# A change to a kernel

A Trainium2 kernel in raw Bass. Each change is traced through the code before it is run; then its result is given, and at the end why.

## The inputs

From the reference program:

~~~python
D_MODEL = 1024
BATCH = 1
SEQ = 512
DEPTH = 1
D_A = 512
HEAD_DIM_A = 128
N_HEADS_A = D_A // HEAD_DIM_A
CHUNK_A = 64
N_HEADS_B = 8
HEAD_DIM_B = 64
D_B = N_HEADS_B * HEAD_DIM_B
IDX_HEADS = 8
IDX_DIM = 64
TOPK_MAX = 256
Q_BLOCK = 128
N_BUCKETS = 32
MAX_DISTANCE = 128
ALPHA = (2 * DEPTH) ** 0.25
BETA = (8 * DEPTH) ** -0.25
LN_EPS = 1e-5
RMS_EPS = 1e-6
SPLITS = [D_A, D_A, D_A, D_A, D_B, D_B, D_B, D_B, IDX_HEADS * IDX_DIM, IDX_DIM, IDX_HEADS, D_MODEL, D_MODEL]
N_IN = sum(SPLITS)
kernel_name = "hgrn2_dsa_gated_hybrid_deepnorm"
_drawn_inputs = setup_inputs
def setup_inputs(seed: int = 0) -> dict:
    key = jax.random.key(seed)
    ks = jax.random.split(key, 12)
    f32 = jnp.float32
    x = jax.random.normal(ks[0], (BATCH, SEQ, D_MODEL), f32)
    w_in = jax.random.normal(ks[1], (DEPTH, D_MODEL, N_IN), f32) * D_MODEL ** -0.5
    b_in = jax.random.normal(ks[2], (DEPTH, N_IN), f32) * 0.02
    w_up_a = jax.random.normal(ks[3], (DEPTH, D_A, D_MODEL), f32) * (D_A ** -0.5) * BETA
    w_up_b = jax.random.normal(ks[4], (DEPTH, D_B, D_MODEL), f32) * (D_B ** -0.5) * BETA
    w_out = jax.random.normal(ks[5], (DEPTH, D_MODEL, D_MODEL), f32) * (D_MODEL ** -0.5) * BETA
    lb_logits = jax.random.normal(ks[6], (DEPTH, D_A), f32) * 0.5
    norm_a_g = 1.0 + 0.02 * jax.random.normal(ks[7], (DEPTH, D_A), f32)
    rel_bias = jax.random.normal(ks[8], (N_BUCKETS, N_HEADS_B), f32) * 0.5
    ln_g = 1.0 + 0.02 * jax.random.normal(ks[9], (DEPTH, D_MODEL), f32)
    ln_b = 0.02 * jax.random.normal(ks[10], (DEPTH, D_MODEL), f32)
    return {"x": x, "w_in": w_in, "b_in": b_in, "w_up_a": w_up_a, "w_up_b": w_up_b, "w_out": w_out,
            "lb_logits": lb_logits, "norm_a_g": norm_a_g, "rel_bias": rel_bias, "ln_g": ln_g, "ln_b": ln_b}
def setup_inputs(seed=0):
    import zlib
    import numpy as np
    out = dict(_drawn_inputs(seed))
    spreads = {}
    factors = {'b_in': 8.0,
     'w_up_b': 2.876,
     'norm_a_g': 8.0,
     'rel_bias': 8.0,
     'ln_g': 2.845,
     'ln_b': 2.92}
    for name, (base, spread) in spreads.items():
        noise = np.random.default_rng([zlib.crc32(name.encode()), seed]).standard_normal(out[name].shape)
        drawn = base * np.exp(spread * noise) if base else spread * noise
        out[name] = __import__('jax').numpy.asarray(drawn.astype(out[name].dtype))
    for name, factor in factors.items():
        out[name] = (out[name] * factor).astype(out[name].dtype)
    return out
~~~

## The kernel

This version passes the check below. Parts that the changes do not touch are left out, as marked.

~~~python
from contextlib import ExitStack
import numpy as np
import concourse.bass as bass
from concourse import mybir
F32 = mybir.dt.float32
F32R = mybir.dt.float32r
I32 = mybir.dt.int32
ALU = mybir.AluOpType
ACT = mybir.ActivationFunctionType
P = 128
D_MODEL, SEQ, DEPTH = 1024, 512, 1
D_A = D_B = 512
HEADS_A, HEADS_B, HEADS_I = 4, 8, 8
# ... lines 14 to 17 left out
KT = D_MODEL // P
TB = SEQ // P
UW = 256
# ... lines 21 to 28 left out
UNITS = ["kiwi", "qi0", "qi1", "zb0", "zb1", "za0", "za1", "qb0", "kb0", "vb0", "vb1", "qb1", "kb1",
         "ia0", "ia1", "fa0", "fa1", "qa0", "qa1", "ga0", "ga1", "ga2", "ga3",
         "gb0", "gb1", "up0", "gb2", "up1", "gb3", "up2", "up3"]
NMAIN = len(UNITS)
# ... lines 33 to 36 left out
WKI = 64 + HEADS_I
NPROJ = [sum(n != "kiwi" and not n.startswith("up") for n in UNITS[:u]) for u in range(NMAIN + 1)]
DOTS = [(b, h) for b in range(1, TB) for h in range(HEADS_I)]
ITEMS = [(b, 4 * g + h) for g in range(2) for b in range(TB) for h in range(4)]
GROUPS = [(g, b) for g in range(2) for b in range(TB)]
QK0 = len(DOTS)
TREE0 = QK0 + len(ITEMS)
# ... lines 44 to 50 stand in the diff
LO_FROM = {19: 73}
SLOTS = {8: 2, 9: 0, 10: 1, 11: 2, 12: 0, 13: 1, 14: 2, 17: 2}
Q_DOTS = 4 * 3
Q_ITEM = [39 + 2 * (i // 2) if i < 16 else 55 + 4 * ((i - 16) // 2) // 3 for i in range(len(ITEMS))]
Q_ATTEND = [Q_ITEM[4 * (i // 4) + 3] + (4 if i < 16 else 3) for i in range(len(ITEMS))]
Q_GROUP = [Q_ATTEND[4 * n + 3] + 1 for n in range(len(GROUPS))]
# ... lines 57 to 63 stand in the diff
FIRST = ((0, 1), (1, 2), (2, 4), (4, 6), (6, 8))
WARM = 8
DMA_SCRATCH, CONST_BYTES, ALIGNED = 4096, 128, 6144
FAR_COPIES = [sum(b >= 2 and h % 4 < 2 for b, h in ITEMS[:i + 1]) for i in range(len(ITEMS))]
# ... lines 68 to 73 left out
def hybrid_kernel(nc, x_t, x_tok, w_units, w_kiwi, b_cols, b_ia, b_vb, lb_cols, g_cols, rel_bias,
                  ln_g, ln_b, one_hot, ident, causal, tree_masks, out):
    with ExitStack() as ctx:
        def sb(name, shape, dt=F32, stack=ctx):
            return stack.enter_context(nc.sbuf_tensor(name, shape, dt))
        def sem(name):
            return ctx.enter_context(nc.semaphore(name))
        sb("align", [P, (ALIGNED - DMA_SCRATCH - CONST_BYTES) // 4])
        x_hi, x_lo = (sb(n, [P, KT, SEQ], F32R) for n in ("x_hi", "x_lo"))
        w_raw = sb("w_raw", [P, 2, KT * UW])
        w_parts, x_raw, gate_a, x_res = [], [], [], []
        for n in ("hi", "lo"):
# ... lines 86 to 95 left out
            sb(f"over_{n}", [P, 3 * KT * UW])
        w_hi, w_lo = w_parts
# ... lines 98 to 100 left out
        with ExitStack() as s:
            with ExitStack() as s2:
# ... lines 103 to 109 stand in the diff
            with ExitStack() as s2:
                relus = sb("relus", [P, 2, SEQ], stack=s2)
            q_lo_23 = sb("q_lo_23", [P, 2, SEQ], F32R, s)
            v_b = sb("v_b", [P, TB, D_B], stack=s)
            with ExitStack() as s2:
                kiwi_raw = sb("kiwi_raw", [P, KT, WKI], stack=s2)
                kiwi_hi, kiwi_lo = (sb(n, [P, KT, WKI], F32R, s2) for n in ("kiwi_hi", "kiwi_lo"))
# ... lines 117 to 124 left out
        with ExitStack() as s:
# ... lines 126 to 138 left out
            att = sb("att", [P, 2, TB, SEQ], stack=s)
            with ExitStack() as s2:
                sq_hi, sq_lo = (sb(n, [P, 2, SEQ], F32R, s2) for n in ("sq_hi", "sq_lo"))
            far = sb("far", [P, 4, 2, SEQ // 2], stack=s)
# ... lines 143 to 169 left out
        bias = sb("bias", [P, 2 * NMAIN])
# ... lines 171 to 177 left out
        prob_sum, prob_rcp = sb("prob_sum", [P, 4]), sb("prob_rcp", [P, 4])
        stats, aggr, rstd = sb("stats", [P, TB, 2, 6]), sb("aggr", [P, TB, 2]), sb("rstd", [P, TB, 2])
# ... lines 180 to 185 stand in the diff
        t5_row = nc.dram_tensor("t5_row", [HEADS_B, T5W], F32).ap()
# ... lines 187 to 193 stand in the diff
        k_hi_done, q_hi_done, wi_done, kiwi_out, k_twice = (
            sem(n) for n in ("k_hi_done", "q_hi_done", "wi_done", "kiwi_out", "k_twice"))
# ... lines 196 to 206 left out
        hi_done, lo_done, lo_dve = sem("hi_done"), sem("lo_done"), sem("lo_dve")
        part_done = sem("part_done")
        proj_out = [sem(f"proj_out{j}") for j in range(2)]
        log_full, log_out = sem("log_full"), [sem(f"log_out{j}") for j in range(2)]
        turn_full, turn_out = sem("turn_full"), [sem(f"turn_out{j}") for j in range(2)]
        pv_done, recur_done = sem("pv_done"), sem("recur_done")
# ... lines 213 to 219 left out
        reset_set, far_f_done, far_done = sem("reset_set"), sem("far_f_done"), sem("far_done")
        dist_end, dist_done = sem("dist_end"), sem("dist_done")
        att_zero, att_done = sem("att_zero"), sem("att_done")
        fac_done, qk_done = sem("fac_done"), sem("qk_done")
        sq_hi_done, sq_done, sq_lo_done = (sem(n) for n in ("sq_hi_done", "sq_done", "sq_lo_done"))
# ... lines 225 to 230 stand in the diff
        def unit_width(u):
            return WKI if u < NMAIN and UNITS[u] == "kiwi" else UW
        def raw(u):
            return kiwi_raw if u == 0 else w_raw[:, u % 2, :].rearrange("p (k n) -> p k n", k=KT)
        def slot(u):
            return SLOTS.get(u, (u + 1) % 2 if 8 < u < 17 else u % 2)
# ... lines 237 to 249 left out
        def wait_split_target(eng, u):
            if u == 8:
                for i in range(2):
                    wait_proj_out(eng, "zb1", i)
                return
            gb3, up2, up3 = (UNITS.index(n) for n in ("gb3", "up2", "up3"))
            last = {NMAIN: gb3, NMAIN + 1: gb3, NMAIN + 2: up2, NMAIN + 3: up3}.get(u)
            if last is None:
                last = max([v for v in range(1, u) if slot(v) == slot(u)], default=0)
            if last >= 1:
                eng.wait_ge(part_done, parts(JOINT.get(last, last), 1))
        def parts(u, i):
            return 2 * u + i if u > 1 else 1 + i if u else 3
# ... lines 263 to 279 stand in the diff
            return [j for j in range(len(FIRST)) if FIRST[j][0] == k]
        def wait_proj_out(eng, name, i):
            eng.wait_ge(proj_out[i], NPROJ[UNITS.index(name)] + 1)
        def wait_log_out(eng, idx):
            eng.wait_ge(log_out[idx % 2], idx // 2 + 1)
        def wait_turn_out(eng, idx):
            eng.wait_ge(turn_out[idx % 2], idx // 2 + 1)
        def wait_tree_out(eng, p):
            wait_log_out(eng, TREE0 + NTREE * (p + 1) - 2)
            wait_log_out(eng, TREE0 + NTREE * (p + 1) - 1)
        def wait_lvl_multiplied(eng, p, lv):
            eng.wait_ge(log_full, TREE0 + NTREE * p + TREE.index(("lv", lv)) + 1)
# ... lines 292 to 297 left out
        def rows(h):
            return slice(64 * (h % 2), 64 * (h % 2) + 64)
# ... lines 300 to 307 left out
        def queries(b):
            return slice(b * P, b * P + P)
        def wait_products(eng, p, lv):
            eng.wait_ge(qk_done, 11 * p + min(2 * lv, 11))
# ... lines 312 to 318 stand in the diff
            return tile.rearrange("p (n w) -> p n w", w=2 * h)
        def strided(base, dims):
            return bass.AP(base.tensor, base.offset, [list(base.ap[0])] + dims)
        def forget_tiles(p):
            return (dec_1, log_1) if p else (dec, k_c)
        def att_blocks(a):
            return strided(att[:, a, 0, 0:P], [[SEQ + P, TB], [1, P]])
# ... lines 326 to 329 left out
        def wait_dist(eng, p, lv):
            eng.wait_ge(dist_done, 6 * p + lv)
# ... lines 332 to 349 left out
        def _(sp):
            def load_half(u, a):
                c = slice(a * KT // 2 * UW, (a + 1) * KT // 2 * UW)
                sp.dma_start(w_raw[:, u % 2, c], w_units[u - 1][:, c]).then_inc(w_in[u % 2][a], 16)
            def both_halves(g):
                for i in range(2):
                    wait_proj_out(sp, f"qb{g}", i)
                    for h in (4 * g + 2 * i, 4 * g + 2 * i + 1):
                        for tile in (q_hi(h), q_lo(h)):
                            sp.dma_start(tile[rows(h + 1), :].bitcast(F32), tile[rows(h), :].bitcast(F32)).then_inc(q_twice[g][i], 16)
            for k in range(KT):
                sp.dma_start(x_tile(k), x_t[:, k, :]).then_inc(x_in[k], 16)
# ... lines 362 to 370 stand in the diff
            sp.dma_start(bias[:], b_cols).then_inc(early_in, 16)
            sp.dma_start(id_sb[:], ident).then_inc(early_in, 16)
            for u in range(3, NU):
                wait_lo(sp, u - 2, 4)
                if u == 21:
                    wait_lvl_multiplied(sp, 0, 4)
# ... lines 377 to 405 left out
        def _(pe):
# ... lines 407 to 410 left out
            def wait_piece(u, k):
                if k % 2 == 0:
                    wait_lo(pe, u, k // 2 + 1)
            def wait_bank(u, i):
                pe.wait_ge(proj_out[i], 1 if u == 3 else NPROJ[u])
            def quarter_f(u, i, j):
# ... lines 417 to 419 left out
                for k in range(4 * j, 4 * j + 4):
                    if i == 0:
                        wait_piece(u, k)
                    mm = split_product(proj_bank[i][:], w_hi[:, slot(u), k, c], w_lo[:, slot(u), k, c],
                                       x_hi[:, k, :], x_lo[:, k, :], k == 0, k == KT - 1)
                if j == 1:
                    mm.then_inc(part_done, 1)
            def opening():
                def queries_product(u, i, k):
# ... lines 429 to 447 stand in the diff
                def kiwi(k):
                    if k % 4 == 0:
                        pe.wait_ge(kiwi_hi_done, k // 4 + 1)
                    wait_piece(0, k)
                    return split_product(kiwi_bank[0:WKI, :], kiwi_hi[:, k, :], kiwi_lo[:, k, :],
                                         x_hi[:, k, :], x_lo[:, k, :], k == 0, k == KT - 1)
# ... lines 454 to 466 left out
            def quarter_joint(u, n):
# ... lines 468 to 470 left out
                dst, two = proj_bank[t % 2][:].rearrange("p (s n) -> p s n", s=2), slice(slot(u), slot(u) + 2)
                for k in range(4 * j, 4 * j + 4):
# ... lines 473 to 475 left out
                    mm = split_product(dst, x_hi[:, k, queries(t)], x_lo[:, k, queries(t)],
# ... lines 477 to 479 left out
            def turn_wi():
                pe.wait_ge(wi_done, 1)
                pe.wait_ge(early_in, 32)
                for t in range(TB):
                    mm = nc.tensor.transpose(turn_bank[0][:, t * HEADS_I:(t + 1) * HEADS_I], wi_t[:, queries(t)],
# ... lines 485 to 488 left out
            def quarter_up(u, i, j):
# ... lines 490 to 499 left out
                for k in range(4 * j, 4 * j + 4):
                    if i == 0:
                        wait_piece(u, k)
                    mm = split_product(up_bank[fill % 4][:], w_hi[:, slot(u), k, c], w_lo[:, slot(u), k, c],
                                       o_hi[:, k, :], o_lo[:, k, :], k % 4 == 0, k % 4 == 3)
                if j == 1:
                    mm.then_inc(part_done, 1)
            def log_slot(idx):
                if idx >= 2:
                    wait_log_out(pe, idx - 2)
# ... lines 510 to 525 stand in the diff
                if b == 0 and h % 2 == 0:
                    pe.wait_ge(q_twice[h // 4][h // 2 % 2], 16 * 4)
                    wait_proj_out(pe, f"kb{h // 4}", h // 2 % 2)
                n = (b + 1) * P
                nc.tensor.matmul(dst[:, 0:n], q_hi(h)[:, queries(b)], k_hl(h)[:, 0:n], start=True, stop=False)
                nc.tensor.matmul(dst[:, 0:n], q_lo(h)[:, queries(b)], k_hl(h)[:, 0:n],
                                 start=False, stop=True).then_inc(log_full, 1)
            def turn_probs(i):
# ... lines 534 to 537 left out
                for c in range(b + 1):
                    mm = nc.tensor.transpose(turn_bank[i % 2][:, queries(c)], prob[:, i % 4, queries(c)], id_sb[:])
                mm.then_inc(turn_full, 1)
            def attend(i):
# ... lines 542 to 549 left out
                for c in range(b + 1):
                    for e in range(2):
                        mm = nc.tensor.matmul(out_bank[n % 2][rows(e), queries(h % 4 // 2)],
# ... lines 553 to 557 left out
            def tree(p, n):
# ... lines 559 to 561 left out
                if kind == "diag":
# ... lines 563 to 565 left out
                    for a in range(2):
                        for t in range(TB):
                            c = (a * TB + t) * 32
                            for i in range(0, P, 32):
                                block = slice(t * P + i, t * P + i + 32)
                                mm = nc.tensor.matmul(dst[i:i + 32, c:c + 32], k_a[:, 2 * p + a, block],
                                                      q_a[:, 2 * p + a, block], start=True, stop=True)
                elif kind == "lv":
# ... lines 574 to 577 left out
                    for a in range(2):
                        for t in range(TB):
# ... lines 580 to 593 left out
                                    parts = [(key[:, 32 * i:32 * i + 32], query[:, 16 * i:16 * i + 16], 32 * i, 0)
                                             for i in range(4)]
# ... lines 596 to 618 stand in the diff
                for s in range(TB):
                    mm = nc.tensor.matmul(bank[:, s * P:SEQ], v_a[:, s, queries(h)], att[:, h % 2, s, s * P:SEQ],
                                          start=(s == 0), stop=(s == TB - 1), skip_group_check=True)
                mm.then_inc(recur_done, 1)
            def mean_square(h):
                i = len(ITEMS) + h
# ... lines 625 to 638 stand in the diff
                for i in items_at(q - 2):
# ... lines 640 to 645 stand in the diff
                    if q == Q_TREE[h // 2] + 9:
                        recur(h)
                    if q == Q_TREE[h // 2] + 10:
                        mean_square(h)
            pe.wait_ge(pool_set, 1)
            for n in range(WARM):
                nc.tensor.matmul(turn_bank[1][:, 0:P], ones_sb[:], ones_sb[:], start=True, stop=True)
# ... lines 653 to 663 left out
            for half in range(2):
                wait_lo(pe, NMAIN + 2 * half + 1, 4)
                for t in range(TB):
                    bank = y_bank[half][t]
# ... lines 668 to 673 left out
                    for k in range(KT):
# ... lines 675 to 677 left out
                        if half == 0:
                            mm = split_product(bank[:], *m, x_hi[:, k, :], x_lo[:, k, :], k == 0, k == KT - 1)
                        else:
                            mm = split_product(bank[:].rearrange("p (s n) -> p s n", s=2), *m,
                                               w_hi[:, 0:2, k, :], w_lo[:, 0:2, k, :], k == 0, k == KT - 1)
                    mm.then_inc(y_full, 1)
        @block.scalar
        def _(act):
            def round_tiles(u, k, done):
                nc.scalar.activation(split_target(u, kiwi_hi, x_hi, w_hi)[:, k, :], raw(u)[:, k, :],
                                     ACT.Copy).then_inc(done, 1)
            def split_first(j):
                act.wait_ge(first_in[j], 16)
# ... lines 691 to 697 stand in the diff
                    wait_split_target(act, u)
                round_tiles(u, slice(4 * a, 4 * a + 4), hi_done)
            def round_x(k):
                act.wait_ge(x_in[k], 16)
                nc.scalar.activation(x_hi[:, k, :], x_tile(k), ACT.Copy).then_inc(x_hi_done, 1)
            def leave_bank(u, i):
# ... lines 704 to 710 left out
                func, b_col = ACT.Identity, bias[:, c:c + 1]
                if kind == "ki":
                    nc.scalar.activation(k_hi2[0:64, :], kiwi_bank[0:64, :], ACT.Identity,
                                         bias=bias[0:64, c:c + 1]).then_inc(k_hi_done, 1)
                    nc.scalar.activation(wi_t, kiwi_bank[64:WKI, :], ACT.Identity,
# ... lines 716 to 724 stand in the diff
                        act.wait_ge(row_out, 16)
                    if name == "kb0" and i == 0:
                        act.wait_ge(t5_done, 2)
                    for h in (2 * tile, 2 * tile + 1):
                        nc.scalar.activation((q_hi if kind == "qb" else k_hl)(h)[rows(h), :], proj_bank[i][rows(h), :],
                                             ACT.Identity, bias=bias[rows(h), c:c + 1]).then_inc(qk_hi_done, 1)
                    return
                elif kind in ("zb", "za"):
                    n = 2 * (u - UNITS.index("zb0")) + i
                    if n == 0:
                        act.wait_ge(x_lo_done, KT)
                    nc.scalar.activation(gate_tiles(n, 1)[:, 0, :], proj_bank[i][:], ACT.Sigmoid, bias=b_col).then_inc(z_sig, 1)
                    return
                elif kind in ("fa", "qa"):
                    dst = (cum if kind == "fa" else q_a)[:, tile, :]
                    if name == "fa0" and i == 0:
                        act.wait_ge(pen_done, TB - 1)
                elif kind == "ga":
                    dst = gate_tiles(tile, 1)[:, 0, :]
# ... lines 744 to 746 left out
                else:
                    dst, func = g_b[:, tile % 4, :], ACT.Sigmoid
                    if tile == 0:
                        act.wait_ge(branch_a, HEADS_A)
                    elif tile >= 4:
                        act.wait_ge(mix_done, tile - 3)
                nc.scalar.activation(dst, proj_bank[i][:], func, bias=b_col).then_inc(proj_out[i], 1)
            def relu(i):
                b, h = DOTS[i]
                act.wait_ge(log_full, i + 1)
# ... lines 757 to 763 stand in the diff
                wait_log_out(act, QK0 + i)
                if i >= 4:
                    act.wait_ge(rcp_done, i // 2 - 1)
                n = (b + 1) * P
                nc.scalar.activation(prob[:, i % 4, 0:n], prob[:, i % 4, 0:n], ACT.Exp,
                                     bias=nmax[:, i % 4:i % 4 + 1], scale=-1.0,
# ... lines 770 to 823 left out
            def tree_copy(p, n):
# ... lines 825 to 829 left out
                bank = log_bank[idx % 2]
                if p:
                    act.wait_ge(recur_done, 2)
                else:
                    act.wait_ge(att_zero, 1)
                if kind == "lv" and m == 0:
                    for odd in range(2):
                        src = bank[64 * odd:64 * odd + 64, 0:4 * 64].rearrange("p (a t n) -> p a t n", a=2, t=TB // 2)
                        base = att[0:64, 0, odd, odd * P + 64:odd * P + P]
                        ins = nc.scalar.activation(strided(base, [[TB * SEQ, 2], [2 * (SEQ + P), TB // 2], [1, 64]]),
                                                   src, ACT.Copy)
                elif kind == "lv":
                    h = LEVELS[m]
                    for row, col in ((0, 0), (64, 32)):
                        keys = slice(row, row + h)
# ... lines 845 to 861 stand in the diff
                    act.wait_ge(att_zero, 1)
                for i in range(0, P, 32):
                    block = strided(att[i:i + 32, 0, 0, i:i + 32], [[TB * SEQ, 2], [SEQ + P, TB], [1, 32]])
                    nc.scalar.activation(block, att_d[i:i + 32], ACT.Copy).then_inc(att_done, 1)
            def squares(h):
                act.wait_ge(recur_done, h + 1)
                if h >= 2:
                    act.wait_ge(branch_a, h - 1)
                nc.scalar.activation(square[:, h % 2, :], out_bank[h % 2][:], ACT.Square).then_inc(sq_done, 1)
                nc.scalar.activation(sq_hi[:, h % 2, :], out_bank[h % 2][:], ACT.Square).then_inc(sq_hi_done, 1)
            def inverse_rms(h):
                i = len(ITEMS) + h
                act.wait_ge(turn_full, i + 1)
                nc.scalar.activation(square[:, h % 2, :], turn_bank[i % 2][:], ACT.Ln,
                                     bias=eps[:, 0:1]).then_inc(turn_out[i % 2], 1)
# ... lines 877 to 882 left out
            def side(q):
# ... lines 884 to 905 left out
                        tree_copy(p, n)
                for p in range(2):
# ... lines 908 to 913 stand in the diff
                for p in range(2):
                    if q == Q_TREE[p] + 8:
                        expand(p)
                for h in range(HEADS_A):
                    if q == Q_TREE[h // 2] + 9:
                        squares(h)
                    if q == Q_TREE[h // 2] + 10:
                        inverse_rms(h)
            nc.scalar.preload_act_table_set("sigmoid_and_others")
            for k in range(KT):
# ... lines 924 to 931 stand in the diff
            nc.scalar.activation(ones_r[:], ones_sb[:], ACT.Copy).then_inc(ones_done, 1)
            act.wait_ge(early_in, 32)
            for q in range(4 * NMAIN):
# ... lines 935 to 984 left out
        def _(dve):
# ... lines 986 to 1003 left out
            def turn_t5(h):
                dve.wait_ge(t5_in, 16)
                src = t5_turned[:, h:h + 4, 2 * P - 1:2 * P]
                nc.vector.tensor_copy(t5[:, h:h + 4, :], strided(src, [[2 * P, 4], [-1, 2 * P]])).then_inc(t5_done, 1)
            def leave_bank(u, i):
                name = UNITS[u]
                kind = name[:2]
                if name == "kiwi" and i == 0:
                    dve.wait_ge(k_hi_done, 1)
                    dve.wait_ge(wi_done, 1)
                    nc.vector.scalar_tensor_tensor(out=k_lo2[0:64, :], in0=kiwi_bank[0:64, :],
                                                   scalar=bias[0:64, 2 * u:2 * u + 1], in1=k_hi2[0:64, :].bitcast(F32),
                                                   op0=ALU.add, op1=ALU.subtract).then_inc(kiwi_out, 1)
                    dve.wait_ge(kiwi_out, 1)
                    nc.vector.tensor_copy(k_lo2[64:P, :], k_lo2[0:64, :]).then_inc(k_twice, 1)
# ... lines 1019 to 1030 stand in the diff
                    if name == "qb0" and i == 1:
                        dve.wait_ge(relu_used, len(DOTS))
                    for e in range(2):
                        h = 2 * tile + e
                        dve.wait_ge(qk_hi_done, hi_before + e + 1)
                        hi = (q_hi if kind == "qb" else k_hl)(h)[rows(h), :]
                        lo = q_lo(h)[rows(h), :] if kind == "qb" else k_hl(h)[rows(h + 1), :]
                        ins = nc.vector.scalar_tensor_tensor(out=lo, in0=proj_bank[i][rows(h), :],
                                                             scalar=bias[rows(h), c:c + 1], in1=hi.bitcast(F32),
                                                             op0=ALU.add, op1=ALU.subtract)
                    ins.then_inc(proj_out[i], 1)
# ... lines 1042 to 1185 left out
            def level_products(p, lv):
# ... lines 1187 to 1199 left out
                    return
                nc.vector.tensor_tensor(groups(k_c[:, ring, :], h)[:, :, 0:h], v[:, :, 0:h], k[:, :, 0:h],
# ... lines 1202 to 1208 stand in the diff
                dve.wait_ge(log_full, idx + 1)
                if kind == "diag":
                    if p:
                        dve.wait_ge(att_done, 4)
                    else:
                        dve.wait_ge(att_zero, 1)
                    mask = strided(masks_sb[:, 16 * (len(LEVELS) - 2):], [[0, 2 * TB], [1, 32]])
                    nc.vector.copy_predicated(att_d[:].rearrange("p a t n -> p (a t) n"), mask,
                                              strided(bank[:], [[32, 2 * TB], [1, 32]])).then_inc(log_out[idx % 2], 1)
                    return
                before = ("lv", m - 1) if m > 2 else ("diag", 0)
                wait_log_out(dve, TREE0 + NTREE * p + TREE.index(before))
# ... lines 1221 to 1224 left out
            def square_lo(h):
                dve.wait_ge(sq_done, h + 1)
                dve.wait_ge(sq_hi_done, h + 1)
                nc.vector.tensor_tensor(sq_lo[:, h % 2, :], square[:, h % 2, :], sq_hi[:, h % 2, :].bitcast(F32),
                                        ALU.subtract).then_inc(sq_lo_done, 1)
            def gate_branch_a(h):
# ... lines 1231 to 1234 left out
                root = square[:, h % 2, :]
                nc.vector.tensor_tensor(root, out_bank[h % 2][:], root, ALU.mult).then_inc(out_out[h % 2], 1)
# ... lines 1237 to 1247 stand in the diff
                done = lo_dve if u else kiwi_lo_done
                nc.vector.tensor_tensor(split_target(u, kiwi_lo, x_lo, w_lo)[:, k, :], raw(u)[:, k, :],
                                        split_target(u, kiwi_hi, x_hi, w_hi)[:, k, :].bitcast(F32),
                                        ALU.subtract).then_inc(done, 1)
# ... lines 1252 to 1362 left out
                if m is not None:
                    merge(m)
# ... lines 1365 to 1371 stand in the diff
                split_lo(0, j)
            dve.wait_ge(early_in, 32)
            for q in range(4 * NMAIN):
# ... lines 1375 to 1404 left out
        def _(pool):
# ... lines 1406 to 1439 left out
            def far_factors(p):
                pool.wait_ge(seg_decay, 5 * (p + 1))
                for n, (dst, x, y) in enumerate(((far_f[:, 2, :, 1:2], far_f[:, 2, :, 2:3], far_g[:, :, 2:3]),
# ... lines 1443 to 1447 left out
                    nc.gpsimd.tensor_tensor(dst, x, y, ALU.mult).then_inc(far_f_done, 1)
            def clear_att():
                pool.wait_ge(cum_done, 4)
                pool.wait_ge(k_done, 4)
                nc.gpsimd.memset(att_d[:], 0.0)
                for a in range(2):
# ... lines 1454 to 1460 stand in the diff
                                split_lo(u, piece)
                if q == Q_ITEM[0] - 1:
                    bias_and_penalty(0)
                    bias_and_penalty(1)
                for i in items_at(q):
                    if i + 2 < len(ITEMS):
# ... lines 1467 to 1502 left out
        kind = name[:2]
# ... lines 1504 to 1534 left out
~~~

## The check

Each version is built for the chip and then run in the instruction-level simulator with its race detector on. The run must end, and the outputs must be finite and agree with the reference within bounds. A version can fail by a data race, a semaphore race, a deadlock, NaN or inf, wrong values, a read of memory that it has not written, or a refusal by the build. The simulator fills memory that was never written with NaN and refuses most reads of bytes that still belong to an earlier tile. The race detector takes semaphore waits and drains, with what follows from them, as order. Queue order serves between TensorE's matmuls and transposes, except in the row-tile case below; on another engine it does not order a compute instruction's write after an earlier compute instruction's read, whatever the distance. It also counts as data races, when nothing orders them, two engines on one PSUM bank and 32-partition quadrant, reads included; two matmuls from different row tiles of one tiling mode into one bank and quadrant; and two Pool instructions in which different Q7 cores both read or both write the same 16 partitions, the cores being counted from each operand's start partition. A wait on an engine's compute instruction covers its earlier compute instructions. Most reads of SBUF or PSUM bytes last written under another tensor's name are refused, padding included.

## Change 1, to the kernel above

~~~diff
--- before.py
+++ after.py
@@ -44,7 +44,7 @@
 N_CONSTS = 6
 T5W = 3 * P
 TREE = [("diag", 0), ("lv", 0), ("lv", 1), ("lv", 2), ("lv", 3), ("lv", 4),
-        ("lv", 5), ("lv", 6), ("128", 0), ("256", 0), ("256", 1)]
+        ("lv", 5), ("lv", 6), ("256", 0), ("256", 1)]
 NTREE = len(TREE)
 JOINT = {UNITS.index(n + "0"): UNITS.index(n + "1") for n in ("vb", "ia")}
 EARLY_HI = {9: 30, 10: 32, 13: 46, 14: 48, 17: 61, 18: 65, 19: 69}
@@ -57,7 +57,8 @@
 Q_PREP = (64, 68)
 Q_NEAR = (72, 81)
 Q_TREE = (73, 83)
-TREE_AT = (0, 1, 2, 2, 4, 4, 6, 6, 7, 7, 7)
+TREE_AT = (0, 1, 2, 2, 4, 4, 6, 6, 7, 7), (1, 1, 2, 2, 4, 4, 6, 6, 7, 7)
+FAR_AT = 7
 Q_MERGE = Q_TREE[1] + 11
 LO_DVE = tuple(range(Q_PREP[0] // 4 + 1, Q_MERGE // 4 + 2))
 ROUNDS = TOPK // 8
@@ -103,7 +104,7 @@
                 k_hi2, k_lo2 = (sb(n, [P, SEQ], F32R, s2) for n in ("k_hi2", "k_lo2"))
             q_lo_01 = sb("q_lo_01", [P, 2, SEQ], F32R, s)
             with ExitStack() as s2:
-                q_hl = sb("q_hl", [P, HEADS_I, SEQ], F32R, s2)
+                q_hi4, q_lo4 = (sb(n, [P, HEADS_I // 2, SEQ], F32R, s2) for n in ("q_hi4", "q_lo4"))
             q_hi_g1, q_lo_g1 = (sb(n, [P, 4, SEQ], F32R, s) for n in ("q_hi_g1", "q_lo_g1"))
             score = {b: sb(f"score{b}", [P, (b + 1) * P], stack=s) for b in range(1, TB)}
             wi_t = score[TB - 1][64:WKI, :]
@@ -180,6 +181,7 @@
         ps = [ctx.enter_context(nc.psum_tensor(f"bank{i}", [P, 512], F32)) for i in range(8)]
         proj_bank, log_bank, turn_bank, out_bank = ps[0:2], ps[2:4], ps[4:6], ps[6:8]
         kiwi_bank = out_bank[0]
+        dots_bank = log_bank + out_bank
         first_bank = proj_bank, (out_bank[1], turn_bank[1])
         up_bank = log_bank + turn_bank
         y_bank = [out_bank + proj_bank, log_bank + turn_bank]
@@ -187,7 +189,8 @@
         x_in = [sem(f"x_in{k}") for k in range(KT)]
         w_in = [[sem(f"w_in{j}_{a}") for a in range(2)] for j in range(2)]
         first_in = [sem(f"first_in{j}") for j in range(len(FIRST))]
-        second_in, second_hi_done = [sem(f"second_in{j}") for j in range(KT // 2)], sem("second_hi_done")
+        second_in = [sem(f"second_in{j}") for j in range(len(FIRST))]
+        second_hi_done, second_lo_done = sem("second_hi_done"), sem("second_lo_done")
         early_in = sem("early_in")
         kiwi_hi_done, kiwi_lo_done, first_hi_done, first_lo_done = (
             sem(n) for n in ("kiwi_hi_done", "kiwi_lo_done", "first_hi_done", "first_lo_done"))
@@ -225,6 +228,7 @@
         rms_done, branch_a, ones_done = (sem(n) for n in ("rms_done", "branch_a", "ones_done"))
         o_hi_done, o_lo_done = sem("o_hi_done"), sem("o_lo_done")
         mix_done, m_hi_done, m_lo_done = (sem(n) for n in ("mix_done", "m_hi_done", "m_lo_done"))
+        mid_full, mid_out = sem("mid_full"), sem("mid_out")
         y_full, y_aggr = sem("y_full"), sem("y_aggr")
         ln_log, ln_rstd, y_done = sem("ln_log"), sem("ln_rstd"), sem("y_done")
         rounds = topk_rounds()
@@ -263,17 +267,15 @@
         def wait_lo(eng, u, n):
             if u == 0:
                 eng.wait_ge(kiwi_lo_done, n)
-            elif u == 1:
-                eng.wait_ge(first_lo_done, len(FIRST))
+            elif u < 3:
+                eng.wait_ge((first_lo_done, second_lo_done)[u - 1], len(FIRST))
             elif u in LO_DVE:
                 eng.wait_ge(lo_dve, 4 * LO_DVE.index(u) + n)
             else:
-                eng.wait_ge(lo_done, 4 * (u - 2 - sum(d < u for d in LO_DVE)) + n)
+                eng.wait_ge(lo_done, 4 * (u - 3 - sum(d < u for d in LO_DVE)) + n)
         def wait_hi(eng, u, j):
             if u == 0:
                 eng.wait_ge(kiwi_hi_done, j // 2 + 1)
-            elif u == 2:
-                eng.wait_ge(second_hi_done, j + 1)
             else:
                 eng.wait_ge(hi_done, 2 * (u - 3) + j // 2 + 1)
         def first_piece(k):
@@ -312,7 +314,7 @@
         def wait_factors(eng, p, lv):
             eng.wait_ge(fac_done, 11 * p + min(2 * lv, 11))
         def tree_at(q):
-            return [(p, n) for p in range(2) for n in range(NTREE) if Q_TREE[p] + TREE_AT[n] == q]
+            return [(p, n) for p in range(2) for n in range(NTREE) if Q_TREE[p] + TREE_AT[p][n] == q]
         def flat(ap):
             return ap.rearrange("p a t -> p (a t)")
         def groups(tile, h):
@@ -362,9 +364,7 @@
                 for j in first_piece(k):
                     c = slice(FIRST[j][0] * UW, FIRST[j][1] * UW)
                     sp.dma_start(w_raw[:, 1, c], w_units[0][:, c]).then_inc(first_in[j], 16)
-                if k % 2 == 0:
-                    c = slice(k * UW, k * UW + 2 * UW)
-                    sp.dma_start(w_raw[:, 0, c], w_units[1][:, c]).then_inc(second_in[k // 2], 16)
+                    sp.dma_start(w_raw[:, 0, c], w_units[1][:, c]).then_inc(second_in[j], 16)
             for a in range(2):
                 k = slice(a * KT // 2, (a + 1) * KT // 2)
                 sp.dma_start(flat(kiwi_raw[:, k, :]), w_kiwi[:, k.start * WKI:k.stop * WKI]).then_inc(kiwi_in[a], 16)
@@ -429,19 +429,16 @@
                     c, dst = slice(i * P, i * P + P), first_bank[u - 1][i][:]
                     if (u, i) == (1, 0):
                         pe.wait_ge(x_hi_done, k + 1)
+                    if i == 0:
                         for j in first_piece(k):
-                            pe.wait_ge(first_hi_done, j + 1)
-                    elif i == 0:
-                        wait_hi(pe, 2, k // 2)
+                            pe.wait_ge((first_hi_done, second_hi_done)[u - 1], j + 1)
                     nc.tensor.matmul(dst, w_hi[:, slot(u), k, c], x_hi[:, k, :], start=(k == 0), stop=False)
                     if (u, i) == (1, 0):
                         pe.wait_ge(x_lo_done, k + 1)
                     nc.tensor.matmul(dst, w_hi[:, slot(u), k, c], x_lo[:, k, :], start=False, stop=False)
-                    if (u, i) == (1, 0):
+                    if i == 0:
                         for j in first_piece(k):
-                            pe.wait_ge(first_lo_done, j + 1)
-                    elif i == 0:
-                        wait_piece(2, k)
+                            pe.wait_ge((first_lo_done, second_lo_done)[u - 1], j + 1)
                     mm = nc.tensor.matmul(dst, w_lo[:, slot(u), k, c], x_hi[:, k, :], start=False, stop=(k == KT - 1))
                     if k == KT - 1:
                         mm.then_inc(part_done, 1)
@@ -510,16 +507,21 @@
                 return log_bank[idx % 2]
             def dots(i):
                 b, h = DOTS[i]
-                dst = log_slot(i)
+                pair = [dots_bank[(i + e) % 4] for e in range(2)]
                 if i == 0:
-                    for name in ("qi0", "qi1"):
-                        wait_proj_out(pe, name, 0)
-                        wait_proj_out(pe, name, 1)
                     pe.wait_ge(k_twice, 2)
+                if b == 1 and h % 2 == 0:
+                    wait_proj_out(pe, f"qi{h // 4}", h // 2 % 2)
+                if i >= 4:
+                    wait_log_out(pe, i - 4)
+                    wait_log_out(pe, i - 3)
                 n = (b + 1) * P
-                nc.tensor.matmul(dst[:, 0:n], q_hl[:, h, queries(b)], k_hi2[:, 0:n], start=True, stop=False)
-                nc.tensor.matmul(dst[:, 0:n], q_hl[:, h, queries(b)], k_lo2[:, 0:n],
-                                 start=False, stop=True).then_inc(log_full, 1)
+                for n_term, (q, k) in enumerate(((q_hi4, k_hi2), (q_lo4, k_hi2), (q_hi4, k_lo2))):
+                    for e in range(2):
+                        mm = nc.tensor.matmul(pair[e][:, 0:n], q[rows(e), h // 2, queries(b)], k[rows(e), 0:n],
+                                              start=(n_term == 0), stop=(n_term == 2))
+                        if n_term == 2:
+                            mm.then_inc(log_full, 1)
             def scores(i):
                 b, h = ITEMS[i]
                 dst = log_slot(QK0 + i)
@@ -596,23 +598,26 @@
                             for keys, later, row, col in parts:
                                 mm = nc.tensor.matmul(dst[row:row + keys.shape[-1], c + col:c + col + later.shape[-1]],
                                                       keys, later, start=True, stop=True)
-                elif kind == "128":
-                    pe.wait_ge(far_done, 6 * p + 4)
-                    for a in range(2):
-                        for t in range(2):
-                            mm = nc.tensor.matmul(dst[:, queries(2 * a + t)], far[:, 0, a, queries(t)],
-                                                  far[:, 1, a, queries(t)], start=True, stop=True)
                 else:
                     pe.wait_ge(far_done, 6 * p + 6)
                     for t in range(2):
                         mm = nc.tensor.matmul(dst[:, t * 256:t * 256 + 256], far[:, 2, m, queries(t)],
                                               far[:, 3, m, :], start=True, stop=True)
                 mm.then_inc(log_full, 1)
+            def mid_blocks(p):
+                wait_turn_out(pe, len(ITEMS) + 2 * p - 2)
+                pe.wait_ge(far_done, 6 * p + 4)
+                for a in range(2):
+                    for t in range(2):
+                        mm = nc.tensor.matmul(turn_bank[0][:, queries(2 * a + t)], far[:, 0, a, queries(t)],
+                                              far[:, 1, a, queries(t)], start=True, stop=True)
+                mm.then_inc(mid_full, 1)
             def recur(h):
                 bank = out_bank[h % 2]
                 pe.wait_ge(att_done, 4 * (h // 2 + 1))
                 pe.wait_ge(out_out[h % 2], len(GROUPS) // 2 + h // 2)
                 wait_tree_out(pe, h // 2)
+                pe.wait_ge(mid_out, h // 2 + 1)
                 if h == 0:
                     wait_proj_out(pe, "ia1", 0)
                     wait_proj_out(pe, "ia1", 1)
@@ -625,14 +630,15 @@
                 pe.wait_ge(ones_done, 1)
                 pe.wait_ge(sq_lo_done, h + 1)
                 wait_turn_out(pe, i - 2)
+                pe.wait_ge(mid_out, h // 2 + 1)
                 nc.tensor.matmul(turn_bank[i % 2][:], ones_r[:], sq_hi[:, h % 2, :], start=True, stop=False)
                 nc.tensor.matmul(turn_bank[i % 2][:], ones_r[:], sq_lo[:, h % 2, :], start=False,
                                  stop=True).then_inc(turn_full, 1)
             def side(q):
                 if q == Q_DOTS:
                     turn_wi()
-                for i in range(2 * (q - Q_DOTS), 2 * (q - Q_DOTS) + 2):
-                    if 0 <= i < len(DOTS):
+                for i in (2 * (q - Q_DOTS), 2 * (q - Q_DOTS) + 2):
+                    if 0 <= i < len(DOTS) and q % 2 == 0:
                         dots(i)
                 for i in attends_at(q):
                     attend(i)
@@ -640,6 +646,9 @@
                     turn_probs(i)
                 for i in items_at(q):
                     scores(i)
+                for p in range(2):
+                    if q == Q_TREE[p] + FAR_AT:
+                        mid_blocks(p)
                 for p, n in tree_at(q):
                     tree(p, n)
                 for h in range(HEADS_A):
@@ -691,7 +700,7 @@
                 round_tiles(1, slice(*FIRST[j]), first_hi_done)
             def split_second(j):
                 act.wait_ge(second_in[j], 16)
-                round_tiles(2, slice(2 * j, 2 * j + 2), second_hi_done)
+                round_tiles(2, slice(*FIRST[j]), second_hi_done)
             def split_hi(u, a):
                 act.wait_ge(w_in[u % 2][a], 16 * ((u - 1) // 2))
                 if a == 0:
@@ -716,9 +725,8 @@
                                          bias=bias[64:WKI, c:c + 1]).then_inc(wi_done, 1)
                     return
                 elif kind == "qi":
-                    for h in (2 * tile, 2 * tile + 1):
-                        nc.scalar.activation(q_hl[rows(h), h, :], first_bank[u - 1][i][rows(h), :], ACT.Identity,
-                                             bias=bias[rows(h), c:c + 1]).then_inc(q_hi_done, 1)
+                    nc.scalar.activation(q_hi4[:, tile, :], first_bank[u - 1][i][:], ACT.Identity,
+                                         bias=b_col).then_inc(q_hi_done, 1)
                     return
                 elif kind in ("qb", "kb"):
                     if name == "qb0" and i == 0:
@@ -757,7 +765,7 @@
                 if i >= 2:
                     act.wait_ge(relu_used, i - 1)
                 n = (b + 1) * P
-                nc.scalar.activation(relus[:, i % 2, 0:n], log_bank[i % 2][:, 0:n], ACT.Relu,
+                nc.scalar.activation(relus[:, i % 2, 0:n], dots_bank[i % 4][:, 0:n], ACT.Relu,
                                      scale=QSCALE).then_inc(log_out[i % 2], 1)
             def softmax_exp(i):
                 b, h = ITEMS[i]
@@ -845,17 +853,24 @@
                         src = bank[keys, :].rearrange("p (a t n) -> p a t n", a=2, t=TB)[:, :, :, col:col + h]
                         base = att[keys, 0, 0, row + h:row + 2 * h]
                         ins = nc.scalar.activation(strided(base, [[TB * SEQ, 2], [SEQ + P, TB], [1, h]]), src, ACT.Copy)
-                elif kind == "128":
-                    for a in range(2):
-                        ins = nc.scalar.activation(
-                            strided(att[:, a, 0, P:2 * P], [[2 * (SEQ + P), 2], [1, P]]),
-                            bank[:, 2 * a * P:2 * a * P + 2 * P].rearrange("p (t n) -> p t n", t=2), ACT.Copy)
                 else:
                     ins = nc.scalar.activation(att[:, m, 0:2, 2 * P:SEQ],
                                                bank[:].rearrange("p (t n) -> p t n", t=2), ACT.Copy)
                 ins.then_inc(log_out[idx % 2], 1)
+            def mid_copies(p):
+                act.wait_ge(mid_full, p + 1)
+                if p:
+                    act.wait_ge(recur_done, 2)
+                else:
+                    act.wait_ge(att_zero, 1)
+                for a in range(2):
+                    ins = nc.scalar.activation(
+                        strided(att[:, a, 0, P:2 * P], [[2 * (SEQ + P), 2], [1, P]]),
+                        turn_bank[0][:, 2 * a * P:2 * a * P + 2 * P].rearrange("p (t n) -> p t n", t=2), ACT.Copy)
+                ins.then_inc(mid_out, 1)
             def expand(p):
                 wait_tree_out(act, p)
+                act.wait_ge(mid_out, p + 1)
                 if p:
                     act.wait_ge(recur_done, 2)
                 else:
@@ -908,6 +923,9 @@
                     for lv in range(1, 7):
                         if q == Q_TREE[p] + (-1, -1, 1, 2, 3, 4)[lv - 1]:
                             level_factors(p, lv)
+                for p in range(2):
+                    if q == Q_TREE[p] + FAR_AT:
+                        mid_copies(p)
                 for p, n in tree_at(q):
                     if TREE[n] != ("lv", 0):
                         tree_copy(p, n)
@@ -924,8 +942,7 @@
                 round_x(k)
                 for j in first_piece(k):
                     split_first(j)
-                if k % 2 == 0:
-                    split_second(k // 2)
+                    split_second(j)
             act.dma_start(rel_sb[:], rel_bias).then_inc(table_in, 16)
             act.dma_start(hot_sb[:], one_hot).then_inc(table_in, 16)
             act.wait_ge(pool_set, 1)
@@ -1019,12 +1036,11 @@
                     nc.vector.tensor_copy(k_hi2[64:P, :], k_hi2[0:64, :]).then_inc(k_twice, 1)
                 elif kind == "qi":
                     c = 2 * u + i
-                    for h in (4 * int(name[2]) + 2 * i, 4 * int(name[2]) + 2 * i + 1):
-                        dve.wait_ge(q_hi_done, h + 1)
-                        ins = nc.vector.scalar_tensor_tensor(
-                            out=q_hl[rows(h + 1), h, :], in0=first_bank[u - 1][i][rows(h), :], scalar=bias[rows(h), c:c + 1],
-                            in1=q_hl[rows(h), h, :].bitcast(F32), op0=ALU.add, op1=ALU.subtract)
-                    ins.then_inc(proj_out[i], 1)
+                    tile = 2 * int(name[2]) + i
+                    dve.wait_ge(q_hi_done, tile + 1)
+                    nc.vector.scalar_tensor_tensor(out=q_lo4[:, tile, :], in0=first_bank[u - 1][i][:], scalar=bias[:, c:c + 1],
+                                                   in1=q_hi4[:, tile, :].bitcast(F32), op0=ALU.add,
+                                                   op1=ALU.subtract).then_inc(proj_out[i], 1)
                 elif kind in ("qb", "kb"):
                     c, tile = 2 * u + i, 2 * int(name[2]) + i
                     hi_before = 4 * (2 * (tile // 2) + (kind == "kb")) + 2 * i
@@ -1202,7 +1218,7 @@
                                         ALU.mult).then_inc(qk_done, 1)
             def tree_place(p, n):
                 kind, m = TREE[n]
-                if kind in ("128", "256") or (kind == "lv" and m < 2):
+                if kind == "256" or (kind == "lv" and m < 2):
                     return
                 idx = TREE0 + NTREE * p + n
                 bank = log_bank[idx % 2]
@@ -1237,11 +1253,11 @@
                 dve.wait_ge(out_out[h % 2], len(GROUPS) // 2 + h // 2 + 1)
                 nc.vector.scalar_tensor_tensor(out=z_a[:, h, :], in0=root, scalar=g_a[:, h:h + 1], in1=z_a[:, h, :],
                                                op0=ALU.mult, op1=ALU.mult).then_inc(branch_a, 1)
-            def split_first(j):
-                dve.wait_ge(first_hi_done, j + 1)
+            def split_first(u, j):
+                dve.wait_ge((first_hi_done, second_hi_done)[u - 1], j + 1)
                 k = slice(*FIRST[j])
-                nc.vector.tensor_tensor(w_lo[:, 1, k, :], raw(1)[:, k, :], w_hi[:, 1, k, :].bitcast(F32),
-                                        ALU.subtract).then_inc(first_lo_done, 1)
+                nc.vector.tensor_tensor(w_lo[:, slot(u), k, :], raw(u)[:, k, :], w_hi[:, slot(u), k, :].bitcast(F32),
+                                        ALU.subtract).then_inc((first_lo_done, second_lo_done)[u - 1], 1)
             def split_lo(u, j):
                 wait_hi(dve, u, j)
                 k = slice(2 * j, 2 * j + 2)
@@ -1365,7 +1381,8 @@
             for k in range(KT):
                 split_x(k)
                 for j in first_piece(k):
-                    split_first(j)
+                    split_first(1, j)
+                    split_first(2, j)
             for j in range(KT // 2):
                 if j % 2 == 0:
                     round_kiwi(j // 2)
@@ -1454,7 +1471,7 @@
                     ins = nc.gpsimd.memset(att_blocks(a), 0.0)
                 ins.then_inc(att_zero, 1)
             def side(q):
-                for u in range(2, NMAIN + 1):
+                for u in range(3, NMAIN + 1):
                     if u not in LO_DVE:
                         for piece in range(4):
                             if q == hi_quarter(u) + (0, 1, 1, 2)[piece]:
~~~

### Trace

1. Hunks in order.
 - `TREE` loses ("128", 0), so `NTREE` goes 11→10. `TREE_AT` becomes one row per pair, and `FAR_AT = 7` is new.
 - `q_hl` [P,8,SEQ] is split into `q_hi4` and `q_lo4` [P,4,SEQ].
 - `dots_bank = log_bank + out_bank` gives the dots four banks.
 - `second_in` now has five entries; `second_lo_done`, `mid_full` and `mid_out` are new.
 - `wait_lo`/`wait_hi` are renumbered for unit 2. SP loads unit 2 in the `FIRST` pieces.
 - `queries_product` waits on the new semaphores.
 - `dots` becomes pairs of 64-row matmuls with three terms and new waits.
 - `mid_blocks`/`mid_copies` move the 128-distance blocks to `turn_bank[0]`; `recur`, `mean_square` and `expand` wait on `mid_out`.
 - ACT and DVE write `q_hi4`/`q_lo4`; DVE takes over the low part of unit 2, and Pool starts from unit 3.

2. Unit 2 loading and splitting. `FIRST` covers k 0..8 in five pieces. SP sends `w_raw[:, 0, c]` for each j with `second_in[j]`, ACT rounds with `second_hi_done`, and DVE subtracts with `second_lo_done`. PE waits for j + 1 of each on i == 0, before k is used. SP's reload of slot 0 (u = 4) does `wait_lo(sp, 2, 4)`, which is `second_lo_done >= 5`, so all pieces have been read. ACT and DVE both run j in the same order after x tile k, so no cycle appears.

3. `lo_done` count. Pool now starts at u = 3, and `4 * (u - 3 - ...) + n` gives 1..4 for u = 3. That matches four `split_lo` pieces per unit. `hi_done` for u = 3 still begins at 1. Both counts close.

4. Tiles. Two [P,4,SEQ] fp32r tiles are 8192 bytes per partition each, 16384 together, the same as `q_hl`. ACT writes `q_hi4[:, tile, :]` on all 128 partitions; head h sits at rows 64·(h%2), tile h//2. DVE writes `q_lo4` likewise after `q_hi_done >= tile + 1`. `dots` reads `q[rows(e), h // 2, ...]` with h even, so e picks the head. `k_hi2` and `k_lo2` hold their lower half again in 64..127, and `k_twice >= 2` covers both copies. The dropped term is lo·lo only.

5. Row tiles in `dots`. The e = 0 matmuls use rows 0–63 and the e = 1 matmuls rows 64–127. Do they share a bank? `pair[e] = dots_bank[(i + e) % 4]` with i even: e = 0 always takes positions 0 or 2, e = 1 takes 1 or 3. The banks differ, and a reuse four dots later waits for `log_out` of i-4 and i-3, whose counts (i-4)//2+1 are met by those relus. No row-tile clash.

6. First use of the two added banks. `side` at q = 12 gives i in (0, 2), so both `dots(0)` and `dots(2)` issue there.
 - `dots(0)` writes `log_bank[0]`, `log_bank[1]`.
 - `dots(2)` writes `dots_bank[2]` = `out_bank[0]` and `dots_bank[3]` = `out_bank[1]`.
 What lived there? `kiwi_bank = out_bank[0]`, and `first_bank = proj_bank, (out_bank[1], turn_bank[1])`, so qi1, i = 0 is accumulated in `out_bank[1]`. It is then read by ACT (`first_bank[u - 1][i][:]` into `q_hi4`) and by DVE (into `q_lo4`).

7. Which waits stand before `dots(2)`? The old `dots(0)` waited for both banks of qi0 and qi1; that loop is removed. Now:
 - `dots(0)`: `k_twice >= 2` and `wait_proj_out(pe, "qi0", 0)`, i.e. `proj_out[0] >= 1`.
 - `dots(2)`: h = 2, so h//4 = 0 and h//2%2 = 1: `wait_proj_out(pe, "qi0", 1)`, i.e. `proj_out[1] >= 1`. With i = 2 there is no `log_out` wait.
 - The drain of qi1, i = 0 is `proj_out[0] >= 2`. It is waited for only by `dots(4)` (h = 4), at q = 14.
 The kiwi bank is closed by `k_twice`, since DVE's read precedes those copies through `kiwi_out`. `out_bank[1]` has no direct wait.

8. Could another wait cover it? A wait on a DVE instruction covers DVE's earlier ones, so `k_twice` would serve if DVE drained qi1 before kiwi. The formula `parts` returns `1 + i` for qi0, 3 for kiwi and 4, 5 for qi1. PE therefore finishes kiwi before qi1, and a drain in that order, or in unit order, puts qi1 after the kiwi copies. The loop that calls `leave_bank` is left out, but a drain of qi1 ahead of kiwi would go against both orders. `proj_out[1] >= 1` is the DVE write for qi0, i = 1, again before qi1.
 Other waits at q = 12: `wait_bank` for u = 3 asks only `proj_out[i] >= 1`; `wait_piece(3, k)` concerns Pool's `lo_done`; `turn_wi` asks `wi_done >= 1`, an ACT kiwi write, `early_in` and `table_in`. None names the qi1 drain.

9. Consequence. qi1 i = 0 finishes on PE as part 4, shortly before unit 3's quarter and `dots`. The e = 1 matmul of `dots(2)` writes `out_bank[1][:, 0:256]` while the ACT Identity read and the DVE `scalar_tensor_tensor` read of that bank have nothing ordering them before it. The Trainium skill on PSUM says two engines on one bank and quadrant must be kept apart by semaphores, as the hardware does not arbitrate. This is a race on order, and could also spoil heads 4 and 5.

10. End of the dots. `dots(22)` uses `out_bank` again, and relu(22), relu(23) release it. `scores(0)` and `scores(1)` wait for `log_out` of 22 and 23 before any `attend`, so that handover is ordered.

11. Tree and mid blocks. `mid_blocks(0)` waits for turn index 30, the last user of `turn_bank[0]`; `mid_blocks(1)` waits for index 32, released by the Ln of `inverse_rms(0)`. `mean_square` waits for `mid_out` h//2 + 1 before writing the turn bank. On PE at `FAR_AT`, `mid_blocks` stands before the "256" entries, so `log_full` of those covers the `far` reads. `wait_tree_out` takes the last two entries, both "256"; `log_slot` of index 9 waits for 7, of 8 for 6, so the earlier level copies are covered. `att` writes by `mid_copies` wait for `att_zero` or `recur_done >= 2`, and `expand` and `recur` wait for `mid_out`. These close.

12. Weighing. The splits, counts, tiles and mid blocks hold. The one open place is `dots(2)` into `out_bank[1]`, where the only wait for qi1's drain comes two dots later. The reservation is the unseen drain order on DVE. Forecast: the race detector is expected to report PE's write against an ACT or DVE read of that bank.

Verdict before the run: it fails with a data race (chance of passing: 15 in 100).

### Result

The version failed with a data race.

~~~text
PsumBankConflict: PSUM bank conflict (core 0): PE WRITE(bank7) and the earlier Activation READ(bank7) both use PSUM bank 7, partitions 0-31, and nothing orders them: the earlier instruction is Activation instruction #28 and engine PE is only synchronized with Activation instructions through #26.
Prior Instruction I-3221 : ACT Activation wait:S[part_done]>=4 out=[dt.float32r@q_hi4_set+1024:[[2048, 128], [1, 512]]] in=[dt.float32@bank7_set:[[512, 128], [1, 512]], dt.float32@bias_set+4:[[62, 128], [1, 1]], 1, 0] func=ActivationFunctionType.Identity  update:S[q_hi_done]++1
Current Instruction I-432 :  PE Matmult out=[dt.float32@bank7_set:[[512, 128], [1, 256]]] in=[dt.float32r@k_hi2_set+32768:[[512, 64], [1, 256]], dt.float32r@q_hi4_set+131712:[[2048, 64], [1, 128]]] start_tensor_calc=True stop_tensor_calc=False tile_size=(64, 128) tile_position=(64, 0) 
~~~

## Trying a fix

Steps 6 to 9 found this fault. `bank7` is `out_bank[1]`; the Activation read filling `q_hi4_set+1024` (tile 2) drains qi1, i = 0. PE's `tile_position=(64, 0)` write, `q_hi4_set+131712`, is e = 1 of `dots(2)`. It needs `proj_out[0] >= 2`, awaited only in `dots(4)`.

~~~diff
--- before.py
+++ after.py
@@ -513,4 +513,6 @@
                 if b == 1 and h % 2 == 0:
                     wait_proj_out(pe, f"qi{h // 4}", h // 2 % 2)
+                    if i == 2:
+                        wait_proj_out(pe, "qi1", 0)
                 if i >= 4:
                     wait_log_out(pe, i - 4)
~~~

The added wait puts DVE's drain of qi1, i = 0 before the write; that drain itself waits for `q_hi_done >= 3`, so the Activation read is ordered too. The old `dots(0)` waited for the same drain at the same quarter, so a deadlock is unlikely. No count or space changes. The remaining risk is a fault in the tree or mid blocks that the early stop hid. Chance of passing: 84 in 100.

The patched version passed the check.

The run confirms that the added wait closes the fault; the patched version was not run on a chip. The patch cures the fault and keeps four dots banks. It makes all of `dots(2)` wait for the drain of qi1, i = 0, though only e = 1 writes that bank. "awaited only in `dots(4)`" is false: `dots(4)` is the first, and `wait_bank` for u = 4 asks `proj_out[0] >= 3`.

## Why change 1 failed

Before the change, `dots(0)` waited for qi0 and qi1, both banks, and the dots wrote `log_bank` only. The Trainium skill on PSUM says that the hardware does not arbitrate a matmul write against a ScalarE read of one bank and quadrant. If they overlap on a chip, the chip raises an error and the read mostly returns wrong data (not run).

The trace in hindsight. Step 7 decided it: no wait before `dots(2)` asks for `proj_out[0] >= 2`. Its "only by `dots(4)`" should read "first", since the `wait_bank` of unit 4 asks for 3. Step 12's "the only wait" is false in the same way. Recounted: `NPROJ` at qi1 is 1, so the wait value is 2; `parts(2, 0)` is 4, which agrees with the `part_done` wait in the message.

Step 8 rested on the left-out `leave_bank` loop. The result settles its doubt for the ACT read: PE was synchronized with Activation only through #26, while the read is #28. The patched version passes with the mid blocks, the tree counts and the row-tile pairing unchanged, which agrees with steps 5, 10 and 11 as far as the simulator goes.

To carry over. When a change spreads a product over PSUM banks that an earlier stage drained, list the last accesses of each added bank by other engines and find a wait, direct or through a chain, that orders each of them before the first write there; splitting one block of waits by head can leave a bank's drain to a later call.
